# A change to a kernel

A Trainium2 kernel in Tile. Each change is traced through the code before it is run; then its result is given, and at the end why.

## The inputs

From the reference program:

~~~python
D_MODEL = 1024
BATCH = 1
SEQ = 256
DEPTH = 2
GRID_W = 64
CTX_LEN = 256
N_MIXERS = 2
D_FF = 4 * D_MODEL
CONV_WIDTH = 31
CONV_DIM = D_MODEL
MLSTM_INNER = 2 * D_MODEL
MLSTM_HEADS = 4
MLSTM_HEAD_DIM = MLSTM_INNER // MLSTM_HEADS
QKV_CONV_WIDTH = 5
CHUNK = 128
N_A = (DEPTH + 1) // 2
N_B = DEPTH // 2
ALPHA = (2 * DEPTH) ** 0.25
BETA = (8 * DEPTH) ** -0.25
LN_EPS = 1e-5
kernel_name = 'hybrid_conformer_mlstm_dit_block'
_drawn_inputs = setup_inputs
def setup_inputs(seed: int = 0) -> dict:
    key = jax.random.key(seed)
    ks = iter(jax.random.split(key, 48))
    def nrm(shape, scale):
        return jax.random.normal(next(ks), shape, jnp.float32) * scale
    D, E, H = D_MODEL, MLSTM_INNER, MLSTM_HEADS
    i_bias = nrm((N_B, 2, H), 0.1)
    f_bias = jnp.linspace(3.0, 6.0, H)[None, None, :] + nrm((N_B, 2, H), 0.1)
    b_gate = jnp.concatenate([i_bias[:, 0], f_bias[:, 0], i_bias[:, 1], f_bias[:, 1]], axis=-1)
    return {
        'x': nrm((BATCH, SEQ, D), 1.0),
        'c': nrm((BATCH, D), 1.0),
        'ctx': nrm((BATCH, CTX_LEN, D), 1.0),
        'c_ctx': nrm((D,), 1.0),
        'ada_w': nrm((DEPTH, D, 6 * D), 0.5 * D ** -0.5),
        'ada_b': nrm((DEPTH, 6 * D), 0.02),
        'ln1_g': 1.0 + nrm((DEPTH, D), 0.05),
        'ln1_b': nrm((DEPTH, D), 0.02),
        'ln2_g': 1.0 + nrm((DEPTH, D), 0.05),
        'ln2_b': nrm((DEPTH, D), 0.02),
        'mlp_w1': nrm((DEPTH, D, D_FF), D ** -0.5),
        'mlp_w2': nrm((DEPTH, D_FF, D), BETA * D_FF ** -0.5),
        'conv_w_pw1': nrm((N_A, D, 2 * CONV_DIM), D ** -0.5),
        'conv_b_pw1': nrm((N_A, 2 * CONV_DIM), 0.02),
        'conv_w_dw': nrm((N_A, CONV_WIDTH, CONV_DIM), CONV_WIDTH ** -0.5),
        'conv_b_dw': nrm((N_A, CONV_DIM), 0.02),
        'conv_ln_g': 1.0 + nrm((N_A, CONV_DIM), 0.05),
        'conv_ln_b': nrm((N_A, CONV_DIM), 0.02),
        'conv_w_pw2': nrm((N_A, CONV_DIM, D), BETA * CONV_DIM ** -0.5),
        'conv_b_pw2': nrm((N_A, D), 0.02),
        'ml_w_up': nrm((N_B, D, 2 * E), D ** -0.5),
        'ml_w_conv': nrm((N_B, QKV_CONV_WIDTH, E), QKV_CONV_WIDTH ** -0.5),
        'ml_b_conv': nrm((N_B, E), 0.02),
        'ml_w_q': nrm((N_B, E, E), E ** -0.5),
        'ml_w_k': nrm((N_B, E, E), E ** -0.5),
        'ml_w_v': nrm((N_B, E, E), E ** -0.5),
        'ml_w_gate': nrm((N_B, 3 * E, 4 * H), (3 * E) ** -0.5),
        'ml_b_gate': b_gate,
        'ml_w_o': nrm((N_B, E, 2 * E), E ** -0.5),
        'ml_b_o': nrm((N_B, 2 * E), 0.02),
        'ml_gn_g': 1.0 + nrm((N_B, E), 0.05),
        'ml_skip': 1.0 + nrm((N_B, E), 0.05),
        'ml_w_down': nrm((N_B, E, D), BETA * E ** -0.5),
    }
def setup_inputs(seed=0):
    import zlib
    import numpy as np
    out = dict(_drawn_inputs(seed))
    spreads = {}
    factors = {'ada_b': 3.146,
     'conv_b_pw1': 8.0,
     'conv_b_dw': 8.0,
     'conv_ln_g': 8.0,
     'conv_ln_b': 22.548,
     'conv_b_pw2': 8.0,
     'ml_b_conv': 8.0,
     'ml_b_o': 25.839,
     'ml_gn_g': 28.757,
     'ml_skip': 27.235}
    for name, (base, spread) in spreads.items():
        noise = np.random.default_rng([zlib.crc32(name.encode()), seed]).standard_normal(out[name].shape)
        drawn = base * np.exp(spread * noise) if base else spread * noise
        out[name] = __import__('jax').numpy.asarray(drawn.astype(out[name].dtype))
    for name, factor in factors.items():
        out[name] = (out[name] * factor).astype(out[name].dtype)
    return out
~~~

## The kernel

This version passes the check below. Parts that the changes do not touch are left out, as marked.

~~~python
from contextlib import ExitStack
import concourse.bass as bass
import concourse.tile as tile
from concourse import mybir
from concourse.masks import make_identity, make_lower_triangular, make_upper_triangular
from concourse._compat import with_exitstack
F32 = mybir.dt.float32
F32R = mybir.dt.float32r
BF16 = mybir.dt.bfloat16
I32 = mybir.dt.int32
AF = mybir.ActivationFunctionType
ALU = mybir.AluOpType
P = 128
D = 1024
DT = D // P
E = 2048
ET = E // P
FF = 4096
T = 512
C = 256
H = 4
DH = E // H
NTAP = 31
L = 128
QTAP = 5
ALPHA = 4.0 ** 0.25
EPS = 1e-5
NEG = -1e30
NW = 4
class Z:
    fd = [3, 6, 7]
    wq0 = 2
    pin0 = True
    nsilu = 2
    nz = 1
    pre4 = 1
    kw2 = 2
    preX = 1
# ... lines 39 to 45 stand in the diff
    ("ln1_g1", DT), ("ln1_b1", DT), ("ln2_g1", DT), ("ln2_b1", DT),
    ("b_pw1", 16), ("cln_g", DT), ("cln_b", DT), ("b_pw2", DT),
    ("b_conv", ET), ("w_conv", ET * QTAP), ("gn_g", ET), ("skip", ET),
    ("b_gate", 64),
]
_OFF = {}
_n = 0
for _name, _w in _VECS:
    _OFF[_name] = (_n, _w)
    _n += _w
NV = _n
SIN = [0.04908738521150206, -1.9713259752628328e-05, 2.375024666952367e-09, -1.362541721690793e-13,
# ... lines 58 to 64 stand in the diff
    con = ctx.enter_context(tc.tile_pool(name="con", bufs=1))
    wp = ctx.enter_context(tc.tile_pool(name="wp", bufs=1))
    tp = ctx.enter_context(tc.tile_pool(name="tp", bufs=1))
    xp = ctx.enter_context(tc.tile_pool(name="xp", bufs=1))
    pp = ctx.enter_context(tc.tile_pool(name="pp", bufs=1, space=PSUM))
    dp = ctx.enter_context(tc.tile_pool(name="dp", bufs=1, space=bass.MemoryType.DRAM))
    uid = [0]
    def nm(s):
        uid[0] += 1
        return f"{s}_{uid[0]}"
    def tmp(tag, dt=F32):
        return tp.tile([P, T], dt, tag=tag, name=nm(tag), bufs={"E": 4, "S": 2, "L": 2, "F": 1}[tag])
    def maker(pool, tag, bufs):
        def make(dt=F32):
            return pool.tile([P, T], dt, tag=tag, name=nm(tag), bufs=bufs)
        return make
    X = maker(xp, "x", DT)
    def psum(tag="mm"):
        return pp.tile([P, 512], F32, tag=tag, name=nm(tag), bufs={"mm": 3, "ln": 2, "fl": 1, "cv": 2}[tag])
    phase = []
    def open_pool(name):
        cm = tc.tile_pool(name=name, bufs=1)
        phase.append(cm)
        return cm.__enter__()
    def close_pool():
        phase.pop().__exit__(None, None, None)
    vecs = con.tile([P, NV], F32, name="vecs")
    nc.sync.dma_start(vecs, vecs_d)
    def V(name, i=0, n=1):
        o = _OFF[name][0]
        return vecs[:, o + i:o + i + n]
# ... lines 96 to 98 left out
    ident = con.tile([P, P], F32, name="ident")
    make_identity(nc, ident)
    ones = con.tile([P, P], F32, name="ones")
    nc.vector.memset(ones, 1.0)
    inv_h = con.tile([P, P], F32, name="inv_h")
    nc.vector.memset(inv_h, 1.0 / DH)
    inv_c = con.tile([P, 1], F32, name="inv_c")
    nc.vector.memset(inv_c, 1.0 / D)
    eps = con.tile([P, 1], F32, name="eps")
    nc.vector.memset(eps, EPS)
    fold = con.tile([P, 16], F32, name="fold")
    nc.vector.tensor_tensor(fold, ident[:, 0:16], ident[:, 32:48], op=ALU.add)
    for j in (2, 3):
        nc.vector.tensor_tensor(fold, fold, ident[:, 32 * j:32 * j + 16], op=ALU.add)
    foldg = con.tile([P, 16], F32, name="foldg")
    nc.vector.tensor_tensor(foldg, ident[:, 0:16], ident[:, 16:32], op=ALU.add)
    for j in range(2, 8):
        nc.vector.tensor_tensor(foldg, foldg, ident[:, 16 * j:16 * j + 16], op=ALU.add)
    def raw_load(src):
        raw = wp.tile([P, 2048], F32, tag="raw", name=nm("raw"), bufs=3)
        nc.sync.dma_start(raw[:, :src.shape[-1]], src)
        return raw
    def split(hi, lo, src):
        c = nc.scalar.copy(hi, src)
        nc.vector.tensor_tensor(lo, src, hi.bitcast(F32), op=ALU.subtract)
        return c.ins
    anchors = []
    def split_w(src, make=None):
        n = src.shape[-1]
        if make is not None:
            his, los = [], []
            for i in range(0, n, T):
                his.append(make(F32R))
                los.append(make(F32R))
                split(his[-1], los[-1], src[:, i:i + T])
            return his, los
        hi = wp.tile([P, 1024], F32R, tag="wh", name=nm("wh"), bufs=NW)[:, :n]
        lo = wp.tile([P, 1024], F32R, tag="wl", name=nm("wl"), bufs=NW)[:, :n]
        anchors.append(split(hi, lo, src))
        return hi, lo
    pin = [False]
    def mm3(ps, wh, wl, xh, xl, start, stop):
        a = nc.tensor.matmul(ps, wh, xh, start=start, stop=False)
        if pin[0]:
            tc.keep_in_program_order(a)
        nc.tensor.matmul(ps, wh, xl, start=False, stop=False)
        nc.tensor.matmul(ps, wl, xh, start=False, stop=stop)
    def mm3t(ps, xh, xl, wh, wl, start, stop):
        nc.tensor.matmul(ps, xh, wh, start=start, stop=False)
        nc.tensor.matmul(ps, xl, wh, start=False, stop=False)
        nc.tensor.matmul(ps, xh, wl, start=False, stop=stop)
    def kcol(w, kt):
        if isinstance(w[0], list):
            w, kt = (w[0][kt // 4], w[1][kt // 4]), kt % 4
        return w[0][:, kt * P:(kt + 1) * P], w[1][:, kt * P:(kt + 1) * P]
    def gemm(*a, **k):
        for _ in gemm_steps(*a, **k):
            pass
    def gemm_steps(w_ap, groups, rhs, n, epi, ko=0, pre=None):
# ... lines 158 to 163 left out
        pre = pre or {}
        raws = {}
        if ko:
            ws, pss = [], []
# ... lines 168 to 180 left out
        for gi, g in enumerate(groups):
# ... lines 182 to 184 left out
            pss = {m: psum()[:, :n] for m in ms}
            for kh in range(kh_n):
                raw = raws.get(g)
                for m in ms:
                    w = pre.get((g, kh, m))
                    if w is None:
                        if raw is None:
                            raw = raw_load(w_ap[g, kh])
# ... lines 193 to 201 left out
        for _ in gemm2_steps(*a, **k):
            pass
    def gemm2_steps(w_ap, groups, rhs, order, epi, keep, ko=0, pre=None):
        ws = dict(pre or {})
        raws = {}
# ... lines 207 to 213 left out
        for i, (s, sl) in enumerate(order):
            r = [(h_[:, sl], l_[:, sl]) for h_, l_ in rhs] if not isinstance(rhs, dict) else rhs[s]
            k0 = ko if i == 0 else 0
            if k0:
                pss = [psum("mm" if m < 3 else "cv")[:, :C] for m in range(k0)]
# ... lines 219 to 240 left out
    ada = [con.tile([P, 48, 2], F32, name=f"ada{l}") for l in range(2)]
    def ada_mm(ps, blocks, v=0, first=True, last=True):
        for kt in range(DT):
# ... lines 244 to 248 left out
    def ada_fold(sb, n, nu=1, tag="fl"):
        tr = psum(tag)
# ... lines 251 to 254 left out
    def ada_load(u):
        ts = []
        for half in range(2):
            raw = raw_load(ada_w[u, half])
            ts += [raw[:, i * 512:(i + 1) * 512] for i in range(4)]
        return ts
    class Ada:
        def __init__(self, u0, nu):
            self.u0, self.nu, self.n = u0, nu, 0
        def mm(self):
# ... lines 265 to 272 left out
        def end(self):
            nu, o = self.nu, _OFF["ada_b0"][0] + 4 * self.u0
            tr = ada_fold(self.sb, 512, nu)
# ... lines 276 to 298 left out
    def ad(l, s, which):
        i = ["sh1", "sc1", "g1", "sh2", "sc2", "g2"].index(which)
        return ada[l][:, i * DT:(i + 1) * DT, s]
    def comb(l, gname, bname, sc, sh, streams=(0, 1)):
        ca = con.tile([P, 2, DT], F32, name=nm("ca"))
        cb = con.tile([P, 2, DT], F32, name=nm("cb"))
# ... lines 305 to 309 left out
    def alpha_cols(gname, bname):
        t = con.tile([P, 2, DT], F32, name=nm("al"))
        nc.vector.tensor_scalar(t[:, 0, :], VA(gname), ALPHA, None, op0=ALU.mult)
        nc.vector.tensor_scalar(t[:, 1, :], VA(bname), ALPHA, None, op0=ALU.mult)
        return t
    LO, HI = slice(0, C), slice(C, T)
    HALVES = [(0, LO), (1, HI)]
    HALVES_D = [slice(0, 512), slice(512, D)]
    class Norm:
# ... lines 319 to 321 left out
        def add(self, t, pin=False):
# ... lines 323 to 338 left out
        def feed(self, t):
            if len(self.ts) == 4:
                self.mean()
            self.add(t)
            if len(self.ts) > 4:
                for x_ in self.ts[self.i:]:
                    self.shift(x_)
# ... lines 346 to 363 left out
        def finish(self):
            n, nb = self.n, self.n // P
            mu = self.col(self.acc, 1.0 / D)
            ms = self.col(self.s2, 1.0 / D)
            nc.vector.tensor_tensor(mu, mu, self.kc, op=ALU.subtract)
            m2 = con.tile([P, nb], F32, name=nm("lc"))
            nc.vector.tensor_tensor(m2, mu, mu, op=ALU.mult)
            nc.vector.tensor_tensor(ms, ms, m2, op=ALU.subtract)
            nc.scalar.activation(ms, ms, AF.Sqrt, bias=eps)
            rn = con.tile([P, 2 * nb], F32, name=nm("lc"))
            nc.vector.reciprocal(rn[:, :nb], ms)
            nc.vector.scalar_tensor_tensor(rn[:, nb:], mu, -1.0, rn[:, :nb], op0=ALU.mult, op1=ALU.mult)
            outp = []
            for i in range(0, 2 * nb, 4):
                dg = tmp("L")
                nc.vector.tensor_tensor(
                    dg.rearrange("p (b c) -> p b c", b=4),
                    ident.rearrange("p (o c) -> p o c", o=1).broadcast_to([P, 4, P]),
                    rn[:, i:i + 4].rearrange("p (b o) -> p b o", o=1).broadcast_to([P, 4, P]), op=ALU.mult)
                ps = psum("ln")
                nc.tensor.matmul(ps, ones, dg, start=True, stop=True)
                outp += [ps[:, j:j + n] for j in range(0, T, n)]
            self.rstd, self.nmr = outp
        def apply(self, f, sl=slice(None)):
            t = self.ts[f][:, sl]
            nc.vector.tensor_tensor(t, t, self.rstd[:, sl], op=ALU.mult)
            nc.vector.tensor_tensor(t, t, self.nmr[:, sl], op=ALU.add)
            return t
# ... lines 392 to 395 left out
        for _ in range(4):
# ... lines 397 to 401 left out
    def affine_half(hi, lo, src, s, ca, cb, f):
        t = tmp("S")[:, :C]
        for o_ in (hi, t):
            nc.scalar.activation(o_, src, AF.Identity, scale=ca[:, s, f:f + 1], bias=cb[:, s, f:f + 1])
        nc.vector.tensor_tensor(lo, t, hi.bitcast(F32), op=ALU.subtract)
    def affine_split(hi, lo, src, ca, cb, f):
        t = tmp("S")
        for s, sl in HALVES:
# ... lines 410 to 412 left out
        nc.vector.tensor_tensor(lo, t, hi.bitcast(F32), op=ALU.subtract)
    qa = open_pool("qa")
    U = maker(qa, "u", 3 * DT)
# ... lines 416 to 422 left out
    o0 = _OFF["ada_b0"][0]
    st = {}
    def start0(f):
        t = X()
        raw = raw_load(ada0_w[f])
# ... lines 428 to 431 left out
        ps = psum("fl")[:, :2 * P]
# ... lines 433 to 435 left out
        st[f] = wr, sb
    def start1(f):
        tr = ada_fold(st[f][1], 2 * P, tag="ln")
# ... lines 439 to 443 left out
        st[f] = split_w(st[f][0][:, 0:KO0 * P])
# ... lines 445 to 447 left out
    pin[0] = Z.pin0
# ... lines 449 to 455 left out
    pin[0] = False
# ... lines 457 to 483 left out
    for t_ in (tab[:, 0:3 * L], tab[:, 3 * L:5 * L]):
# ... lines 485 to 487 left out
        nc.vector.tensor_tensor(t_, t_, tz, op=ALU.add)
        nc.vector.scalar_tensor_tensor(tz, t_, -1.0, t_, op0=ALU.mult, op1=ALU.max)
        nc.vector.tensor_scalar(t_, tz, -1.0, L / 4, op0=ALU.mult, op1=ALU.add)
        nc.vector.tensor_tensor(sq_, t_, t_, op=ALU.mult)
# ... lines 492 to 494 left out
        nc.vector.scalar_tensor_tensor(t_, tz, SIN[0], t_, op0=ALU.add, op1=ALU.mult)
# ... lines 496 to 508 left out
    for h_ in range(2):
# ... lines 510 to 515 left out
    def gate_w(part, t):
        t3 = t.rearrange("p (k c) -> p k c", c=32)
        raw = raw_load(wg_d[part])
# ... lines 519 to 521 left out
    wgp = [gate_w(0, qa.tile([P, T], F32, name="wgq0")),
           con.tile([P, T], F32, name="wgq").rearrange("p (k c) -> p k c", c=32)]
    nc.gpsimd.memset(wgp[1], 0.0)
    wqs = []
    def wgq_step():
        kt = len(wqs)
# ... lines 528 to 531 left out
        raw = raw_load(wqT[kt])
# ... lines 533 to 544 left out
    A = padp.tile([P, 4, D], F32, name="A")
# ... lines 546 to 548 left out
    def pw1_epi(m, ps):
# ... lines 550 to 557 left out
        tr = psum("ln")
# ... lines 559 to 565 left out
        sl = slice(h * 512, (h + 1) * 512)
# ... lines 567 to 589 left out
        for i, g_ in enumerate((G1, G2)):
# ... lines 591 to 604 left out
    def token_norm(tt):
        mv = con.tile([P, 4], F32, name=nm("mv"))
# ... lines 607 to 613 left out
    def pre_pw2(g):
        raw = raw_load(pw2[g, 0])
# ... lines 616 to 634 left out
    cb = adp.tile([P, 2, D], F32, name="cb")
    hp = open_pool("hidp")
    HD = maker(hp, "hid", 2 * DT)
    lnp = norm_pair(maker(hp, "ln", 3))
    sact = {0: [], 1: []}
    def silu(s):
        for f in range(DT):
            if f % 2 == 0:
                tr = psum("ln")
            xn = tr[:, f % 2 * C:f % 2 * C + C]
# ... lines 645 to 655 left out
    for _ in silu(0):
# ... lines 657 to 659 left out
        nc.vector.tensor_tensor(gb[:, s, :], ad(0, s, "g1"), VA("b_pw2"), op=ALU.mult)
    for s, sl in HALVES:
# ... lines 662 to 665 left out
    def ln1_half(s, sl):
        lnp[s].finish()
        if not cab:
            cab.extend(comb(0, "ln1_g0", "ln1_b0", "sc2", "sh2"))
        for f in range(DT):
            xn = lnp[s].apply(f)
            if s == 0:
                uu.append((U(F32R), U(F32R)))
            affine_half(uu[f][0][:, sl], uu[f][1][:, sl], xn, s, *cab, f)
    def pw2_epi(m, ps, s, sl):
        nc.vector.scalar_tensor_tensor(x[m][:, sl], ps, ad(0, s, "g1")[:, m:m + 1], x[m][:, sl],
                                       op0=ALU.mult, op1=ALU.add)
        lnp[s].feed(x[m][:, sl])
        if m == 2 * 4 - 1:
            ln1_half(s, sl)
    side = silu(1)
    for _ in gemm2_steps(pw2, range(4), sact, HALVES, pw2_epi, HD, ko=4, pre=pre2):
        for _ in range(Z.nsilu):
            next(side, None)
    def mlp(w1, w2, uu, res, n, g2, feed, hmake, after, each1=None, each=None, keep=None, pre=None):
        def part(c):
            hid = {}
            def e1(m, ps, s=None, sl=slice(0, n)):
                r, q = tmp("E")[:, :ps.shape[-1]], tmp("E")[:, :ps.shape[-1]]
                nc.scalar.activation(r, ps, AF.Relu)
                nc.vector.tensor_tensor(q, r, r, op=ALU.mult)
                if m not in hid:
                    if n == T:
                        hid[m] = hmake(F32R), hmake(F32R)
                    else:
                        t = hmake(F32R)
                        hid[m] = t[:, :n], t[:, n:2 * n]
                split(hid[m][0][:, sl], hid[m][1][:, sl], q)
                if each1:
                    each1(c, m, s)
            groups = range(4 * c, 4 * c + 4)
            if keep and c == 0:
                gemm2(w1, groups[:3], uu, HALVES, e1, keep, ko=3)
                gemm(w1, groups[3:], uu, n, lambda m, ps: e1(m + 6, ps))
            else:
                gemm(w1, groups, uu, n, e1, ko=0 if c else 3 + Z.pre4 if pre else 3, pre=pre if c == 0 else None)
            after(c)
            def e2(m, ps, s=None, sl=slice(0, n)):
                for s_, g, sl_ in g2:
                    if s is None or s == s_:
                        p_ = ps if s is not None else ps[:, sl_]
                        nc.vector.scalar_tensor_tensor(res[m][:, sl_], p_, g[:, m:m + 1], res[m][:, sl_],
                                                       op0=ALU.mult, op1=ALU.add)
                if c == 3:
                    feed(m, s)
                if each:
                    each(c, m, s)
            hs = [hid[i] for i in range(8)]
            if keep and c == 3:
                gemm2(w2[c], range(4), hs, HALVES[::-1], e2, keep)
            else:
                gemm(w2[c], range(4), hs, n, e2, ko=Z.kw2)
        for c in range(4):
            part(c)
    al = alpha_cols("ln1_g0", "ln1_b0")
    def after0(c):
        if c == 0:
            for f in range(DT):
                nc.vector.tensor_scalar(x[f], x[f], al[:, 0, f:f + 1], al[:, 1, f:f + 1], op0=ALU.mult, op1=ALU.add)
    ada_g2, ada_n = Ada(10, 2), AdaRows(0, 48)
    nc.sync.dma_start(cb, cc_d.rearrange("(o s) c -> o s c", o=1).broadcast_to([P, 2, D]))
    for s_ in range(2):
        for h_ in HALVES_D:
            sg_ = tmp("E")
            nc.scalar.activation(sg_, cb[:, s_, h_], AF.Sigmoid)
            nc.vector.tensor_tensor(cb[:, s_, h_], cb[:, s_, h_], sg_, op=ALU.mult)
    def each1(c, m, s):
        if c == 0 and s != 0:
            if m in (3, 5):
                ada_g2.mm()
            elif m == 7:
                ada_g2.end()
        if c:
            ada_n.step()
    def each0(c, m, s):
# ... lines 746 to 752 stand in the diff
        if m == 7:
            lns[s].finish()
            if not cab1:
                ada_n.flush()
                cab1.extend(comb(1, "ln2_g0", "ln2_b0", "sc1", "sh1"))
            if s == 1:
                for _ in u1_half(s):
                    pass
    def u1_half(s):
        for f in range(DT):
            xn = lns[s].apply(f)
            t = U(F32R)
            affine_half(t[:, LO], t[:, HI], xn, s, *cab1, f)
            u1[s].append((t[:, LO], t[:, HI]))
            yield
    mlp(w1_0, w2_0, uu, x, T, [(s, ad(0, s, "g2"), sl) for s, sl in HALVES], feed0, HD, after0, each1, each0, keep=U)
    al = alpha_cols("ln2_g0", "ln2_b0")
    close_pool()
    close_pool()
    qc = open_pool("qc")
    XM = maker(qc, "xm", 16)
    def B(name):
        return qc.tile([P, 2, C + 4], F32, tag="pad", name=nm(name), bufs=4)
    v_dr = [dp.tile([P, 4, DH], F32, name=f"v_dr{h}") for h in range(H)]
    zs_dr = [dp.tile([P, 8, C], F32, name=f"zs_dr{h}") for h in range(H)]
    xc_dr = [dp.tile([P, 4, T], F32, name=f"xc_dr{m}") for m in range(4)]
    xl_dr = [dp.tile([P, 8, C], F32, name=f"xl_dr{m}") for m in range(2)]
    def z_epi(m, ps):
        sg = tmp("E")
# ... lines 782 to 799 stand in the diff
    def x_epi(m, ps):
        pad = B("pad5")
        nc.gpsimd.memset(pad[:, :, 0:2], 0.0)
        nc.gpsimd.memset(pad[:, :, C + 2:C + 4], 0.0)
        mid = pad[:, :, 2:C + 2]
        nc.scalar.copy(mid, s2_(ps))
        nc.scalar.dma_start(xl_dr[m // 8][:, m % 8, :], pad[:, 1, 2:C + 2])
        hi, lo = XM(F32R), (X if m % 2 else U)(F32R)
        nc.scalar.copy(hi, ps)
        nc.vector.tensor_tensor(s2_(lo), mid, s2_(hi.bitcast(F32)), op=ALU.subtract)
        xm.append((hi, lo))
        acc, sg = tmp("E"), tmp("E")
        nc.scalar.activation(s2_(acc), pad[:, :, 0:C], AF.Identity, scale=V("w_conv", m * QTAP), bias=V("b_conv", m))
        for k in range(1, QTAP):
            nc.vector.scalar_tensor_tensor(s2_(acc), pad[:, :, k:k + C], V("w_conv", m * QTAP + k), s2_(acc),
                                           op0=ALU.mult, op1=ALU.add)
        nc.scalar.activation(sg, acc, AF.Sigmoid)
        nc.vector.tensor_tensor(acc, acc, sg, op=ALU.mult)
        nc.scalar.dma_start(xc_dr[m // 4][:, m % 4, :], acc)
        sk = tmp("E")
        nc.scalar.mul(sk[:, :C], acc[:, HI], V("skip", m))
        nc.scalar.dma_start(zs_dr[m // 4][:, 4 + m % 4, :], sk[:, :C])
    gemm(up_x, range(8), u1, T, x_epi)
    gps = psum("cv")
    seen = set()
    def gate_acc(j, w, t, last=False):
        nc.tensor.matmul(gps[32 * j:32 * j + 32, :], w, t, start=j not in seen, stop=last,
                         tile_position=(0, 32 * j), skip_group_check=True)
        seen.add(j)
    wgv = gate_w(2, qc.tile([P, T], F32, name="wgv"))
    vts = []
    def v_epi(m, ps):
        vt = B("vt").rearrange("p a b -> p (a b)")[:, :T]
        nc.scalar.copy(vt, ps)
        vts.append(vt)
        flush()
        late.append(lambda: v_out(m, vt))
    def v_out(m, vt):
# ... lines 838 to 840 left out
        tr = psum("ln")
        for b in range(4):
            nc.tensor.transpose(tr[:, b * P:(b + 1) * P], vt[:, b * P:(b + 1) * P], ident)
        vk = tmp("E")
        nc.scalar.copy(vk, tr)
# ... lines 846 to 851 left out
    def xc_load(m0):
        rx = raw_load(xc_dr[m0 // 4].rearrange("p b c -> p (b c)"))
        make = U if m0 < 12 else XC
        for j in range(4):
            hi, lo = make(F32R), make(F32R)
            split(hi, lo, rx[:, j * T:(j + 1) * T])
            xcs.append((hi, lo))
    vstep = 0
    for _ in gemm_steps(wv, range(8), xm, T, v_epi):
# ... lines 861 to 868 left out
    XC, RR = maker(qd, "xc", 8), maker(qd, "rr", 4)
    rx = raw_load(wq[0, 0])
    preq = {(0, 0, m): split_w(rx[:, m * 1024:(m + 1) * 1024]) for m in (0, 1)}
# ... lines 872 to 874 left out
    nc.sync.dma_start(rk, wg_d[1].rearrange("p (k c) -> p k c", c=16))
    S = {}
    xcl = [(h_[:, HI], l_[:, HI]) for h_, l_ in xcs]
# ... lines 878 to 889 left out
    def pair(p):
# ... lines 891 to 906 left out
        for m in range(ET):
            if m % 2 == 0:
                raw = raw_load(wk[p, m // 2])
                ws = [split_w(raw[:, i * 1024:(i + 1) * 1024]) for i in range(2)]
# ... lines 911 to 917 left out
            if p == 1 and m % 4 == 2:
                rx = raw_load(xc_dr[m // 4].rearrange("p b c -> p (b c)"))
# ... lines 920 to 938 left out
    def decay(_):
# ... lines 940 to 957 left out
        nc.scalar.activation(ex, fa, AF.Exp, scale=-1.0)
# ... lines 959 to 1003 left out
    rx = raw_load(wo[0, 0, 0])
# ... lines 1005 to 1010 left out
    qe = open_pool("qe")
# ... lines 1012 to 1016 left out
    XL, OG, PW = maker(qe, "xl", ET), maker(qe, "og", 13), maker(qe, "pw", 14)
    BO, ES = [lambda n_=n_, w_=w_, b_=b_: qe.tile([P, 2, w_], F32, tag=n_, name=nm(n_), bufs=b_) for n_, w_, b_ in (("bo", DH, 1), ("es", C, 2))]
    BLK = [slice(0, P), slice(P, C)]
    pw = {}
    def weights(h):
        es = ES()
        short = PW(F32R)
        for d in range(2):
# ... lines 1025 to 1028 left out
            for i, b in enumerate(blocks[d]):
# ... lines 1030 to 1042 left out
                if q1 - q0 == C:
                    t = PW(F32R)
                    hi, lo = t[:, LO], t[:, HI]
                else:
                    hi, lo = short[:, 2 * d * P:(2 * d + 1) * P], short[:, (2 * d + 1) * P:(2 * d + 2) * P]
# ... lines 1048 to 1056 left out
        for d in range(2):
            for t in range(2):
                nc.tensor.matmul(den[:, 2 * d + t:2 * d + t + 1], es[:, d, BLK[t]], ones[:, 0:1], start=True, stop=True)
        rden[h] = rd = con.tile([P, 2, 2], F32, name=nm("rden"))
# ... lines 1061 to 1065 left out
        nc.vector.reciprocal(rd, rd)
    xls = []
    for i in range(2):
        rx = raw_load(xl_dr[i].rearrange("p b c -> p (b c)"))
        for j in range(8):
            t = XL(F32R)
            split(t[:, LO], t[:, HI], rx[:, j * C:(j + 1) * C])
            xls.append((t[:, LO], t[:, HI]))
    og, yy, rden = {}, {}, {}
    def gate_o(h):
        bo = BO()
        nc.sync.dma_start(bo, bo_d[h:h + 1].broadcast_to([P, 2 * DH]).rearrange("p (d c) -> p d c", d=2))
        for d in range(2):
            pss = [psum() for _ in range(2)]
            for q in range(4):
                ws = preo if (h, d, q) == (0, 0, 0) else None
                if ws is None:
                    raw = raw_load(wo[h, d, q])
                for i in range(2):
                    w = ws[i] if ws else split_w(raw[:, i * 1024:(i + 1) * 1024])
                    for t in range(2):
                        for k in range(2):
                            kt = 4 * q + 2 * i + k
                            sl = slice(k * 512, (k + 1) * 512)
                            mm3t(pss[t], xls[kt][0][:, BLK[t]], xls[kt][1][:, BLK[t]], w[0][:, sl], w[1][:, sl],
                                 kt == 0, kt == ET - 1)
                        if q == 3 and i == 1:
                            og[h, d, t] = o_ = OG()
                            nc.vector.tensor_tensor(o_, pss[t], bo[:, d, :], op=ALU.add)
                            nc.scalar.activation(o_, o_, AF.Sigmoid)
                    yield
    def attend(h):
        rv = raw_load(v_dr[h].rearrange("p b c -> p (b c)"))
        vs = [split_w(rv[:, i * 1024:(i + 1) * 1024]) for i in range(2)]
        yield
        st_, mv = con.tile([P, 2, 6], F32, name=nm("gst")), con.tile([P, 2, 4], F32, name=nm("gmv"))
        hs = []
        for t in range(2):
            for d in range(2):
                ps = psum("cv")
                bl = [b for b in blocks[d] if rng[d, b][0] <= t * P < rng[d, b][1]]
                for i, b in enumerate(bl):
                    hi, lo = pw[h, d, b]
                    sl = slice(t * P - rng[d, b][0], t * P - rng[d, b][0] + P)
                    vh, vl = [v_[:, (b % 2) * DH:(b % 2 + 1) * DH] for v_ in vs[b // 2]]
                    mm3t(ps, hi[:, sl], lo[:, sl], vh, vl, i == 0, i == len(bl) - 1)
                o_ = og[h, d, t]
                nc.vector.scalar_tensor_tensor(o_, ps, rden[h][:, d, t:t + 1], o_, op0=ALU.mult, op1=ALU.mult)
                yield
            hj = og[h, 0, t]
            nc.vector.tensor_tensor(hj, hj, og[h, 1, t], op=ALU.add)
            nc.vector.bn_stats(st_[:, t, :], hj)
            nc.vector.bn_aggr(mv[:, t, 0:2], st_[:, t, :])
            hs.append(hj)
            yield
        rz = raw_load(zs_dr[h].rearrange("p b c -> p (b c)"))
        nc.scalar.activation(mv[:, :, 2:3], mv[:, :, 1:2], AF.Sqrt, bias=eps)
        nc.vector.reciprocal(mv[:, :, 2:3], mv[:, :, 2:3])
        nc.vector.scalar_tensor_tensor(mv[:, :, 3:4], mv[:, :, 0:1], -1.0, mv[:, :, 2:3], op0=ALU.mult, op1=ALU.mult)
        yield
        for t in range(2):
            nc.scalar.activation(hs[t], hs[t], AF.Identity, scale=mv[:, t, 2:3], bias=mv[:, t, 3:4])
        yield
        yy[h] = []
        for jp in range(2):
            tr = psum("ln")
            for jj in range(2):
                j = 2 * jp + jj
                for t in range(2):
                    nc.tensor.transpose(tr[:, jj * C + t * P:jj * C + (t + 1) * P], hs[t][:, j * P:(j + 1) * P], ident)
            y = og[h, 1, jp]
            for jj in range(2):
                j, sl = 2 * jp + jj, slice(jj * C, (jj + 1) * C)
                nc.vector.scalar_tensor_tensor(y[:, sl], tr[:, sl], V("gn_g", 4 * h + j), rz[:, (4 + j) * C:(5 + j) * C],
                                               op0=ALU.mult, op1=ALU.add)
            nc.vector.tensor_tensor(y, y, rz[:, 2 * jp * C:2 * (jp + 1) * C], op=ALU.mult)
            hi, lo = OG(F32R), OG(F32R)
# ... lines 1143 to 1175 stand in the diff
            acc_ += per
            while acc_ >= 1:
                acc_ -= 1
# ... lines 1179 to 1215 stand in the diff
    return w.reshape(k // 1024, 8, P, o // 256, 2, P).transpose(3, 0, 2, 4, 1, 5).reshape(o // 256, k // 1024, P, 2048)
def _cols(v):
    return v.reshape(-1, P).T
def _layout(np, i):
    g = {k: np.asarray(v) for k, v in i.items()}
    a = {}
    a["xT"] = np.concatenate([g["ctx"][0], g["x"][0]], axis=0).T
    vec = {
        "c_ctx": _cols(g["c_ctx"]), "c": _cols(g["c"][0]),
        "b_pw1": _cols(g["conv_b_pw1"][0]),
        "cln_g": _cols(g["conv_ln_g"][0]), "cln_b": _cols(g["conv_ln_b"][0]),
        "b_pw2": _cols(g["conv_b_pw2"][0]), "b_conv": _cols(g["ml_b_conv"][0]),
        "w_conv": g["ml_w_conv"][0].T.reshape(ET, P, QTAP).transpose(1, 0, 2).reshape(P, ET * QTAP),
        "gn_g": _cols(g["ml_gn_g"][0]), "skip": _cols(g["ml_skip"][0]),
        "b_gate": np.tile(g["ml_b_gate"][0], (P, 4)),
    }
    for l in range(2):
        vec[f"ada_b{l}"] = _cols(g["ada_b"][l])
        for n in ("ln1_g", "ln1_b", "ln2_g", "ln2_b"):
            vec[f"{n}{l}"] = _cols(g[n][l])
    a["vecs_d"] = np.concatenate([vec[n] for n, _ in _VECS], axis=1)
    a["wdw_d"] = np.concatenate([g["conv_w_dw"][0], g["conv_b_dw"][0][None]], axis=0)
    aw = g["ada_w"].reshape(2, DT, P, 6 * D)
    a["ada_w"] = aw[0].reshape(2, 4, P, 12, 512).transpose(3, 0, 2, 1, 4).reshape(12, 2, P, 2048)
    a["ada1_w"] = g["ada_w"][1].T.reshape(24, 2, P, D).transpose(0, 2, 1, 3).reshape(24, P, 2 * D)
    a["cc_d"] = np.stack([g["c_ctx"], g["c"][0]])
    a["ada0_w"] = aw[0, :, :, :2 * D].reshape(DT, P, 2, DT, P).transpose(3, 1, 0, 2, 4).reshape(DT, P, 2048)
    a["wg_d"] = g["ml_w_gate"][0].reshape(3, ET, P, 16).transpose(0, 2, 1, 3).reshape(3, P, 256)
    pw1 = g["conv_w_pw1"][0].reshape(D, 2, DT, P).transpose(0, 2, 1, 3)[:, :, ::-1, :].reshape(D, 2 * D)
    a["pw1a"] = pw1[:, :512].reshape(DT, P, 512)
    a["pw1"] = _blocks(pw1[:, 512:])
# ... lines 1247 to 1253 stand in the diff
    a["wo"] = g["ml_w_o"][0].reshape(4, 4, P, 2, H, DH).transpose(4, 3, 0, 2, 1, 5).reshape(H, 2, 4, P, 2048)
    a["bo_d"] = g["ml_b_o"][0].reshape(2, H, DH).transpose(1, 0, 2).reshape(H, 2 * DH)
# ... lines 1256 to 1264 stand in the diff
    import concourse.bacc as _bacc
    import concourse.tile as _tile
    from concourse import mybir as _mybir
    from concourse.bass_utils import run_bass_kernel_spmd as _run
    nc = _bacc.Bacc("TRN2", target_bir_lowering=False, num_devices=1)
    arrays, args = _layout(_np, inputs), []
# ... lines 1271 to 1278 stand in the diff
~~~

## The check

Each version is built for the chip and then run in the instruction-level simulator with its race detector on. The run must end, and the outputs must be finite and agree with the reference within bounds. A version can fail by a data race, a semaphore race, a deadlock, NaN or inf, wrong values, a read of memory that it has not written, or a refusal by the build. The simulator fills memory that was never written with NaN and refuses most reads of bytes that still belong to an earlier tile. Tile gives a tile its slot at its first write; tiles of one tag take their slots in the order in which the code first writes them, while other ready work may be reordered; a deadlock over slots is found when the kernel is built.

## Change 1, to the kernel above

~~~diff
--- before.py
+++ after.py
@@ -39,7 +39,7 @@
     pipeS = 1
     apsum = 'mm'
     dpsum = 'mm'
-    att = [['o0', 'G0 W0 W1', 2], ['o1', 'A0 W2', 1.6], ['o2', 'A1 W3 D0', 2.1], ['o3', 'A2', 1], ['D1 D2', 'A3', 1.2], ['D3', '', 0]]
+    att = [['o0', 'G0 W0 W1', 2], ['o1', 'A0 W2', 1.6], ['o2', 'A1 W3', 1.6], ['o3', 'A2', 1], ['D0 D1 D2', 'A3', 1.2]]
 _VECS = [
     ("c_ctx", DT), ("c", DT), ("ada_b0", 48), ("ada_b1", 48),
     ("ln1_g0", DT), ("ln1_b0", DT), ("ln2_g0", DT), ("ln2_b0", DT),
@@ -58,7 +58,7 @@
        4.5547093986116045e-18, -9.525127885874304e-23]
 MAGIC = 1.5 * 2.0 ** 23
 @with_exitstack
-def hybrid_kernel(ctx: ExitStack, tc: tile.TileContext, xT, vecs_d, cc_d, wdw_d, ada0_w, ada_w, ada1_w, wg_d, pw1a, pw1, pw2, w1_0, w2_0,
+def hybrid_kernel(ctx: ExitStack, tc: tile.TileContext, xT, vecs_d, cc_d, rows_d, wdw_d, ada0_w, ada_w, ada1_w, wg_d, pw1a, pw1, pw2, w1_0, w2_0,
                   w1_1, w2_1, up_x, up_z, wv, wo, bo_d, wk, wq, wqT, wdown, out):
     nc = tc.nc
     PSUM = bass.MemoryType.PSUM
@@ -746,7 +746,7 @@
         if c < 3:
             ada_n.step()
     lns = norm_pair(maker(hp, "ln", 3))
-    cab1, u1, hl = [], {0: [], 1: []}, []
+    cab1, u1 = [], {0: [], 1: []}
     def feed0(m, s):
         sl = HALVES[s][1]
         lns[s].feed(x[m][:, sl])
@@ -782,18 +782,33 @@
         nc.scalar.activation(sg[:, :C], ps, AF.Sigmoid)
         nc.vector.tensor_tensor(sg[:, C:], ps, sg[:, :C], op=ALU.mult)
         nc.scalar.dma_start(zs_dr[m // 4][:, m % 4, :], sg[:, C:])
+    g_dr = [dp.tile([D], F32, name=f"g_dr{i}") for i in range(2)]
+    for i, o in enumerate((2 * DT, 5 * DT)):
+        nc.scalar.dma_start(g_dr[i].rearrange("(f p) -> p f", p=P), ada[1][:, o:o + DT, 1])
+    hl = [[xp.tile([P, T], F32, name=f"hl{t}{h_}") for h_ in range(2)] for t in range(2)]
+    def rows():
+        for h_ in range(2):
+            fm = []
+            for f in range(4 * h_, 4 * h_ + 4):
+                if f % 2 == 0:
+                    fm.append(tmp("E"))
+                nc.vector.tensor_scalar(fm[-1][:, f % 2 * C:f % 2 * C + C], x[f][:, HI], al[:, 0, f:f + 1],
+                                        al[:, 1, f:f + 1], op0=ALU.mult, op1=ALU.add)
+            yield
+            for t in range(2):
+                tr = psum("ln")
+                for j in range(4):
+                    nc.tensor.transpose(tr[:, j * P:(j + 1) * P], fm[j // 2][:, j % 2 * C + t * P:j % 2 * C + (t + 1) * P],
+                                        ident)
+                nc.scalar.copy(hl[t][h_], tr)
+            yield
     side = u1_half(0)
+    side2 = rows()
     for i, _ in enumerate(gemm_steps(up_z, range(8), u1[1], C, z_epi, ko=3)):
-        if i % Z.nz == 0:
-            next(side, None)
-    for _ in side:
-        pass
-    for f in range(0, DT, 2):
-        t = xp.tile([P, T], F32, name=f"hl{f}")
-        for i in range(2):
-            nc.vector.tensor_scalar(t[:, i * C:(i + 1) * C], x[f + i][:, HI], al[:, 0, f + i:f + i + 1],
-                                    al[:, 1, f + i:f + i + 1], op0=ALU.mult, op1=ALU.add)
-            hl.append(t[:, i * C:(i + 1) * C])
+        next(side if i < DT else side2, None)
+    for s_ in (side, side2):
+        for _ in s_:
+            pass
     xm = []
     def s2_(t):
         return t.rearrange("p (s t) -> p s t", s=2)
@@ -1143,33 +1158,53 @@
             split(hi, lo, y)
             yy[h] += [(hi[:, sl], lo[:, sl]) for sl in (LO, HI)]
             yield
-    g1 = ad(1, 1, "g1")
-    t_ = [X(), X()]
-    ln = Norm(C, [t_[0][:, LO], t_[0][:, HI], t_[1][:, LO]])
-    def down(h, tag):
+    st1, mv1 = con.tile([P, 2, 2, 6], F32, name="st1"), con.tile([P, 2, 3], F32, name="mv1")
+    dacc = {}
+    def down(h):
+        if h == 0:
+            for t in range(2):
+                for h_ in range(2):
+                    dacc[t, h_] = psum("fl" if t and h_ else "mm")
+            for h_ in range(2):
+                g1r.append(PW())
+                nc.sync.dma_start(g1r[h_], row(g_dr[0][h_ * T:(h_ + 1) * T]))
+        last = h == H - 1
+        ws = []
         for q in range(2):
             raw = raw_load(wdown[h, q])
-            for i in range(4):
-                if i % 2 == 0:
-                    w = split_w(raw[:, i * 512:i * 512 + 1024])
-                m = 4 * q + i
-                ps = psum(tag)[:, :C]
-                pin[0] = h == H - 1 and m == 7
-                for kt in range(4):
-                    mm3(ps, *kcol(w, (i % 2) * 4 + kt), *yy[h][kt], kt == 0, kt == 3)
-                pin[0] = False
-                nc.vector.scalar_tensor_tensor(hl[m], ps, g1[:, m:m + 1], hl[m], op0=ALU.mult, op1=ALU.add)
-                if h == H - 1:
-                    ln.feed(hl[m])
-                yield
+            for i in range(2):
+                w = split_w(raw[:, i * D:(i + 1) * D], XL if last else None)
+                ws.append(w if last else tuple([v_[:, h_ * T:(h_ + 1) * T] for h_ in range(2)] for v_ in w))
+                if not last:
+                    kt = 2 * q + i
+                    for t in range(2):
+                        for h_ in range(2):
+                            down_mm(h, kt, t, h_, ws[kt])
+                    yield
+        if last:
+            for t in range(2):
+                for h_ in range(2):
+                    for kt in range(4):
+                        down_mm(h, kt, t, h_, ws[kt])
+                    tm, r = tmp("E"), hl[t][h_]
+                    nc.vector.tensor_tensor(tm, dacc[t, h_], g1r[h_], op=ALU.mult)
+                    nc.vector.tensor_tensor(r, r, tm, op=ALU.add)
+                    nc.vector.bn_stats(st1[:, t, h_, :], r)
+                    yield
+    def down_mm(h, kt, t, h_, w):
+        yh, yl = yy[h][kt]
+        mm3t(dacc[t, h_], yh[:, BLK[t]], yl[:, BLK[t]], w[0][h_], w[1][h_], h == 0 and kt == 0, h == H - 1 and kt == 3)
+    def row(src):
+        return src.rearrange("(o c) -> o c", o=1).broadcast_to([P, src.shape[0]])
+    def root(mv, st):
+        nc.vector.bn_aggr(mv[:, 0:2], st.rearrange("p h c -> p (h c)"))
+        nc.scalar.activation(mv[:, 2:3], mv[:, 1:2], AF.Sqrt, bias=eps)
+        nc.vector.reciprocal(mv[:, 2:3], mv[:, 2:3])
+    g1r = []
     def chain(names):
         for n_ in names.split():
-            if n_[0] == "D":
-                yield from down(int(n_[1]), "mm" if main_is_down else "fl")
-            else:
-                yield from dict(G=decay, W=weights, o=gate_o, A=attend)[n_[0]](int(n_[1]))
+            yield from dict(G=decay, W=weights, o=gate_o, A=attend, D=down)[n_[0]](int(n_[1]))
     for main, side, per in Z.att:
-        main_is_down = main[0] == "D"
         side = chain(side)
         acc_ = 0.0
         for _ in chain(main):
@@ -1179,37 +1214,118 @@
                 next(side, None)
         for _ in side:
             pass
-    pre1 = {}
+    pre1 = []
     for g_ in range(2):
         rx = raw_load(w1_1[g_, 0])
-        for m in range(2 * g_, min(2 * g_ + 2, 3 + Z.pre4)):
-            pre1[m] = split_w(rx[:, (m % 2) * 1024:(m % 2 + 1) * 1024])
-    ln.finish()
+        for m in range(2):
+            pre1.append(split_w(rx[:, m * 1024:(m + 1) * 1024]))
+    trs = []
+    last = down(H - 1)
+    for t in range(2):
+        for h_ in range(2):
+            next(last)
+        root(mv1[:, t], st1[:, t])
+        if t == 0:
+            trs = [psum(n_) for n_ in ("ln", "ln", "cv", "cv")]
+        for h_ in range(2):
+            nc.vector.tensor_scalar(hl[t][h_], hl[t][h_], mv1[:, t, 0:1], mv1[:, t, 2:3], op0=ALU.subtract, op1=ALU.mult)
+            for j in range(4):
+                f = 4 * h_ + j
+                nc.tensor.transpose(trs[f // 2][:, f % 2 * C + t * P:f % 2 * C + (t + 1) * P],
+                                    hl[t][h_][:, j * P:(j + 1) * P], ident)
+    for _ in last:
+        pass
     close_pool()
     ca, cb = comb(1, "ln1_g1", "ln1_b1", "sc2", "sh2", (1,))
-    al = alpha_cols("ln1_g1", "ln1_b1")
     qf = open_pool("qf")
-    U, HD = maker(qf, "u", DT), maker(qf, "hid", 2 * DT)
+    U, HD = maker(qf, "u", DT), maker(qf, "hid", 8)
     u2 = []
     for f in range(DT):
-        xn = ln.apply(f)
-        t, y = U(F32R), tmp("S")[:, :C]
-        nc.scalar.activation(t[:, LO], xn, AF.Identity, scale=ca[:, 1, f:f + 1], bias=cb[:, 1, f:f + 1])
-        nc.vector.tensor_scalar(y, xn, ca[:, 1, f:f + 1], cb[:, 1, f:f + 1], op0=ALU.mult, op1=ALU.add)
-        nc.vector.tensor_tensor(t[:, HI], y, t.bitcast(F32)[:, LO], op=ALU.subtract)
-        u2.append((t[:, LO], t[:, HI]))
-    def after1(c):
-        if c == 0:
-            for f in range(DT):
-                nc.vector.tensor_scalar(hl[f], hl[f], al[:, 0, f:f + 1], al[:, 1, f:f + 1], op0=ALU.mult, op1=ALU.add)
-    ln = Norm(C, [t[:, :C] for t in [qf.tile([P, T], F32, name=f"ln{i}") for i in range(3)]])
-    mlp(w1_1, w2_1, u2, hl, C, [(1, ad(1, 1, "g2"), slice(0, C))], lambda m, s: ln.feed(hl[m]), HD, after1, pre=pre1)
-    ln.finish()
-    for f in range(DT):
-        xn = ln.apply(f)
-        t = tmp("E")[:, :C]
-        nc.scalar.activation(t, xn, AF.Identity, scale=V("ln2_g1", f), bias=V("ln2_b1", f))
-        nc.sync.dma_start(out[f * P:(f + 1) * P, :], t)
+        t = U(F32R)
+        affine_half(t[:, LO], t[:, HI], trs[f // 2][:, f % 2 * C:f % 2 * C + C], 1, ca, cb, f)
+        u2.append(t)
+    rws = [qf.tile([P, D], F32, name=f"row{i}") for i in range(5)]
+    for r, src in zip(rws, [rows_d[i] for i in range(4)] + [g_dr[1]]):
+        nc.sync.dma_start(r, row(src))
+    ln1g, ln1b, ln2g, ln2b, g2r = rws
+    hid = {}
+    def up_mm(ps, w, kt):
+        wh, wl = kcol(w, kt)
+        a = lambda stop: nc.tensor.matmul(ps, wh, u2[kt], start=kt == 0, stop=stop)
+        b = lambda: nc.tensor.matmul(ps[:, LO], wl, u2[kt][:, LO], start=False, stop=False)
+        if kt < DT - 1:
+            a(False)
+            b()
+        else:
+            b()
+            a(True)
+    def up_out(m, ps):
+        q = tmp("E")
+        nc.scalar.copy(q[:, HI], ps[:, HI])
+        nc.vector.tensor_tensor(q[:, LO], ps[:, LO], q[:, HI], op=ALU.add)
+        nc.vector.scalar_tensor_tensor(q[:, HI], q[:, LO], 0.0, q[:, LO], op0=ALU.max, op1=ALU.mult)
+        hid[m] = t = HD(F32R)
+        split(t[:, LO], t[:, HI], q[:, HI])
+    raws = {}
+    def weights1(m):
+        if m % 2 == 0:
+            raws["u"] = raw_load(w1_1[m // 2, 0])
+        return split_w(raws["u"][:, m % 2 * D:(m % 2 + 1) * D])
+    def weights2(j):
+        if j % 2 == 0:
+            raws["d"] = raw_load(w2_1[j // 2])
+        return split_w(raws["d"][:, j % 2 * D:(j % 2 + 1) * D])
+    def up(m):
+        w, ps = weights1(m), psum()
+        for kt in range(DT):
+            up_mm(ps, w, kt)
+        up_out(m, ps)
+    NF = FF // P
+    facc = {}
+    def fin_mm(j, t, h_, w):
+        sl = slice(h_ * T, (h_ + 1) * T)
+        mm3t(facc[t, h_], hid[j][:, t * P:(t + 1) * P], hid[j][:, C + t * P:C + (t + 1) * P], w[0][:, sl], w[1][:, sl],
+             j == 0, j == NF - 1)
+    def dn(j):
+        w = weights2(j)
+        for t in range(2):
+            for h_ in range(2):
+                fin_mm(j, t, h_, w)
+    pss = [psum("fl" if m == 3 else "mm") for m in range(4)]
+    for kt in range(DT):
+        for m in range(4):
+            up_mm(pss[m], pre1[m], kt)
+    for m in range(4):
+        up_out(m, pss[m])
+    for t in range(2):
+        for h_ in range(2):
+            facc[t, h_] = psum("cv" if t else "ln")
+    for m in range(4, NF, 2):
+        up(m)
+        up(m + 1)
+        dn(m - 4)
+        dn(m - 3)
+        if m == 6:
+            for t in range(2):
+                for h_ in range(2):
+                    r, sl = hl[t][h_], slice(h_ * T, (h_ + 1) * T)
+                    nc.vector.scalar_tensor_tensor(r, r, ALPHA, ln1g[:, sl], op0=ALU.mult, op1=ALU.mult)
+                    nc.vector.scalar_tensor_tensor(r, ln1b[:, sl], ALPHA, r, op0=ALU.mult, op1=ALU.add)
+    ws = [weights2(j) for j in range(NF - 4, NF)]
+    for t in range(2):
+        for h_ in range(2):
+            for j in range(NF - 4, NF):
+                fin_mm(j, t, h_, ws[j - NF + 4])
+            tm, r, sl = tmp("E"), hl[t][h_], slice(h_ * T, (h_ + 1) * T)
+            nc.vector.tensor_tensor(tm, facc[t, h_], g2r[:, sl], op=ALU.mult)
+            nc.vector.tensor_tensor(r, r, tm, op=ALU.add)
+            nc.vector.bn_stats(st1[:, t, h_, :], r)
+        root(mv1[:, t], st1[:, t])
+        for h_ in range(2):
+            r, sl, o_ = hl[t][h_], slice(h_ * T, (h_ + 1) * T), tmp("E")
+            nc.vector.scalar_tensor_tensor(r, r, mv1[:, t, 0:1], ln2g[:, sl], op0=ALU.subtract, op1=ALU.mult)
+            nc.vector.scalar_tensor_tensor(o_, r, mv1[:, t, 2:3], ln2b[:, sl], op0=ALU.mult, op1=ALU.add)
+            nc.sync.dma_start(out[t * P:(t + 1) * P, sl], o_)
     close_pool()
 def _blocks(w):
     k, o = w.shape
@@ -1247,7 +1363,9 @@
     a["pw2"] = _blocks(g["conv_w_pw2"][0])
     for l in range(2):
         a[f"w1_{l}"] = _blocks(g["mlp_w1"][l])
-        a[f"w2_{l}"] = np.stack([_blocks(g["mlp_w2"][l][c * D:(c + 1) * D]) for c in range(4)])
+    a["w2_0"] = np.stack([_blocks(g["mlp_w2"][0][c * D:(c + 1) * D]) for c in range(4)])
+    a["w2_1"] = g["mlp_w2"][1].reshape(16, 2, P, D).transpose(0, 2, 1, 3).reshape(16, P, 2 * D)
+    a["rows_d"] = np.stack([g[n][1] for n in ("ln1_g", "ln1_b", "ln2_g", "ln2_b")])
     a["up_x"] = _blocks(g["ml_w_up"][0][:, :E])
     a["up_z"] = _blocks(g["ml_w_up"][0][:, E:])
     a["wv"] = _blocks(g["ml_w_v"][0])
@@ -1256,9 +1374,9 @@
     a["wk"] = (g["ml_w_k"][0].T.reshape(2, 2, 4, P, 8, 2, P).transpose(0, 4, 3, 1, 5, 2, 6).reshape(2, 8, P, 2048))
     a["wq"] = _blocks(g["ml_w_q"][0])
     a["wqT"] = g["ml_w_q"][0].T.reshape(ET, P, E)
-    a["wdown"] = (g["ml_w_down"][0].reshape(H, 4, P, 2, 4, P).transpose(0, 3, 2, 4, 1, 5).reshape(H, 2, P, 2048))
+    a["wdown"] = g["ml_w_down"][0].reshape(H, 2, 2, P, D).transpose(0, 1, 3, 2, 4).reshape(H, 2, P, 2 * D)
     return {k: np.ascontiguousarray(v) for k, v in a.items()}
-_NAMES = ["xT", "vecs_d", "cc_d", "wdw_d", "ada0_w", "ada_w", "ada1_w", "wg_d", "pw1a", "pw1", "pw2", "w1_0", "w2_0", "w1_1", "w2_1", "up_x",
+_NAMES = ["xT", "vecs_d", "cc_d", "rows_d", "wdw_d", "ada0_w", "ada_w", "ada1_w", "wg_d", "pw1a", "pw1", "pw2", "w1_0", "w2_0", "w1_1", "w2_1", "up_x",
           "up_z", "wv", "wo", "bo_d", "wk", "wq", "wqT", "wdown"]
 def kernel(**inputs):
     import numpy as _np
@@ -1271,8 +1389,8 @@
     for name in _NAMES:
         arr = arrays[name]
         args.append(nc.dram_tensor(name, arr.shape, _mybir.dt.from_np(arr.dtype), kind="ExternalInput").ap())
-    o = nc.dram_tensor("out_0", (D, C), _mybir.dt.float32, kind="ExternalOutput").ap()
+    o = nc.dram_tensor("out_0", (C, D), _mybir.dt.float32, kind="ExternalOutput").ap()
     with _tile.TileContext(nc) as tc:
         hybrid_kernel(tc, *args, o)
     r = _run(nc, [{n: arrays[n] for n in _NAMES}], core_ids=[0])
-    return _np.ascontiguousarray(r.results[0]["out_0"].T).reshape(1, C, D)
+    return _np.ascontiguousarray(r.results[0]["out_0"]).reshape(1, C, D)
~~~

### Trace

1. The hunks in order.
 - `Z.att`: D0 moves out of the o2 phase; the last phase becomes `'D0 D1 D2'` beside `A3`. It touches the order of the tags `og`, `mm`, `pw`, `wh`.
 - Signature: adds `rows_d`.
 - `cab1, u1`: drops the list `hl`.
 - After `z_epi`: DRAM `g_dr`, four `hl` tiles [128, 512], generator `rows()` on tags `E` and `ln`.
 - Down projection: `dacc` in three `mm` banks and one `fl`; last-head weights in `XL`; `g1r` in `PW`.
 - Tail: `pre1`, transposes into `ln`/`cv`, a token-major MLP with `facc` in `ln`/`cv`, and `hid` in 8 slots.
 - Host: layouts of `w2_1`, `rows_d`, `wdown`, and output (C, D).

2. `rows()`. For each `h_`, `fm` gets two `E` tiles of [128, 512], each holding two feature tiles of 256 tokens. The transpose source `fm[j // 2][:, j % 2 * C + t * P: ...]` is 128 wide, and j = 3, t = 1 ends at 256+256 = 512. The copy fills `hl[t][h_]` completely. `al` was rebound to ln2_g0/ln2_b0 before this point, and rows read x after layer 0 ended. Both generators are drained after the z gemm, so `hl` has its writer.

3. `g_dr` is filled with `ada[1][:, o:o + DT, 1]`. Offset 16 is g1 and 40 is g2, by the order in `ad`. DRAM order is f*128+p, the natural feature order, and the later `row(...)` reads match it. Tile tracks the write and the read through the tile `g_dr[i]`.

4. Layout of the down weights. `reshape(H, 2, 2, P, D)` transposed (0,1,3,2,4) puts row block kt = 2q+i at columns i*1024. `raw[:, i * D:(i + 1) * D]` takes exactly that. The start flag is on h = 0, kt = 0 and the stop on h = 3, kt = 3, one accumulation group per bank, so no second start clears another group's bits.

5. Does the new phase order keep the `og` tag within its slots? The pool line is `maker(qe, "og", 13)`, unchanged. Writers of the tag: `og[h, d, t] = o_ = OG()` in `gate_o`, four per head, and `hi, lo = OG(F32R), OG(F32R)` in `attend`, two per `jp`, four per head, kept in `yy[h]` until `down(h)`.
 Phase o0: four tiles, `og[0]`.
 Phase o1 with A0: afterwards `og[1]` (4) and `yy[0]` (4) are alive, 8.
 Phase o2 with A1 at 1.6: step 4 writes two `og[2]` tiles, 10 alive. `attend` has yields 1 (loads), 2-4 (t = 0), 5-7 (t = 1), 8, 9, then 10 and 11 for jp. After main step 7 the side has made 11 steps (7*1.6 = 11.2). jp = 0 takes hi and lo, 12, then frees `og[1,1,0]`, 11; jp = 1 takes two, 13, then `og[1,1,1]` and both `hj` tiles go, leaving 10. Step 8 writes the last two, 12. This phase fits.

6. Phase o3 with A2 at rate 1. Alive at its start: `yy[0]` 4, `yy[1]` 4, `og[2]` 4, total 12, since D0 no longer runs in the o2 phase. Main step 4 (d = 0, q = 3) reaches `OG()` for t = 0: slot 13. For t = 1 it needs a fourteenth. Which release can come first?
 - `og[2,0,t]` is `hj`, read by the transposes of both jp, so its last read is in jp = 1.
 - `og[2,1,jp]` becomes `y`, whose last read is `split(hi, lo, y)`. That needs new `og` slots for hi and lo, written in the code after `og[3,0,1]`, so they cannot take a slot ahead of it. The jp = 1 pair stands later still, though the transposes themselves need only `ln`.
 For `hj`, the jp = 1 transposes need another `ln` tile: does that free a slot without hi/lo?

7. Following that question: the jp = 1 transposes write another `tr = psum("ln")`, of which there are two. The jp = 0 tile is read by the `scalar_tensor_tensor` lines into y = `og[2,1,0]`, needing no new slot; jp = 1 likewise writes `og[2,1,1]`. So if A2 instructions run ahead of the blocked ones, both `hj` tiles, `og[2,0,0]` and `og[2,0,1]`, can be released with no hi/lo. Step 6 listed the releases too pessimistically: two slots can come free. Then `og[3,0,1]` takes one, and `og[3,1,0]` the other. The count is now yy0 4, yy1 4, `og[2,1,*]` 2, `og[3]` 3, total 13.

8. Next is `og[3,1,1]`, slot fourteen again. `og[2,1,0]` and `og[2,1,1]` wait for splits into hi/lo, which come after `og[3,1,1]` in the tag. `og[3,*]` wait for A3, whose hi/lo are later still; its hj transposes read the sum with `og[3,1,t]`. For t = 0, `og[3,0,0]` is read by the jp transposes, whose y is `og[3,1,jp]`, and rstd/mean come after both t, so all need `og[3,1,1]`. Only `yy[0]` or `yy[1]` remain, freed by D0 or D1.

9. Can D0 run ahead? Its first matmul writes `dacc[0,0]`, a `mm` tile, and with `dacc[0,1]` and `dacc[1,0]` it needs all three `mm` banks; the tag has `"mm": 3`. Those tiles stay open through D3. Freeing any `yy[0]` tile takes matmuls into all four `dacc` banks, as `down_mm` runs over t and h_ for each kt. The bank of `pss[1]` of o3, d = 1 is released only after `tensor_tensor(o_, pss[t], bo...)` writes `og[3,1,1]`, the blocked write. Two banks remain for three tiles, so `dacc[1,0]` gets none and no `yy[0]` tile loses its last reader. D1 adds into the same tiles. The cycle is closed: `og[3,1,1]` waits for `yy[0]`, `yy[0]` for `dacc[1,0]`, `dacc[1,0]` for the bank that `og[3,1,1]` must drain.

10. Would the earlier order have broken at the same count? There D0 stood before o3, so `yy[0]` was gone; with `yy[1]`, `og[2]`, `og[3]` there were 12, and the releases of the `og[2]` tiles supplied the rest. Thirteen sufficed, and the difference is exactly four tiles.

11. Remaining places. Last `down`: 4 splits of 4 `XL` tiles are 16 of 16, after the xls readers. `pre1` takes 4 of 4 `wh`. `up_mm` starts a whole bank at kt = 0 and adds `wl` to LO only. `hid` peaks at 8 of 8 at m = 6. `facc` follows the reads of `trs`. `w2_1` columns match `weights2`. The GpSimd engine gains no PSUM operand.

12. Weighing: the arithmetic and layouts traced hold, while the slot cycle at `og[3,1,1]` does not depend on timing and would be met at the build, before any value is computed. The forecast is a deadlock over slots.

Verdict before the run: it deadlocks (chance of passing: 10 in 100).

### Result

The version deadlocked.

~~~text
DeadlockException: Deadlock detected!
Tile og_2029_12921 (needed by I-12923, InstTensorTensor from kernel.py::123) is waiting for a slot of tag 'og' of pool 'qe' (bufs=13); all of that tag's slots are held by og_1847_11944, og_1848_11945, og_1850_11956, og_1851_11957, og_1932_12403, og_1933_12404, og_1935_12415, og_1936_12416, og_1981_12643, og_1982_12652, og_2017_12857, og_2018_12866, og_2028_12920.
Tile mm_2051_13045 (needed by I-13061, InstMatmult from kernel.py::147) is waiting for a slot of tag 'mm' of pool 'pp' (bufs=3); all of that tag's slots are held by mm_2020_12874, mm_2021_12875, mm_2050_13044.
Tile wh_2076_13162 (needed by I-13164, InstTensorCopy from kernel.py::122) is waiting for a slot of tag 'wh' of pool 'wp' (bufs=4); all of that tag's slots are held by wh_2057_13054, wh_2064_13080, wh_2070_13111, wh_2073_13141.
Tile raw_2088_13263 (needed by I-13264, InstDMACopy from kernel.py::119) is waiting for a slot of tag 'raw' of pool 'wp' (bufs=3); all of that tag's slots are held by raw_2075_13160, raw_2082_13222, raw_2085_13240.
If the tiles on a line above must be live at the same time, raise bufs= for their tag or give some of them another tag.
  line 1393, in kernel: with _tile.TileContext(nc) as tc:
~~~

## Trying a fix

Steps 8 and 9 found this: og_2029 is `og[3, 1, 1]`, slot fourteen of 13, and mm_2051 is `dacc[1, 0]`, behind mm_2020 and mm_2021. A repair must let A2 retire its y tiles without `og`; tag `x` likely lies idle after W3.

~~~diff
--- before.py
+++ after.py
@@ -1155,5 +1155,6 @@
                                                op0=ALU.mult, op1=ALU.add)
             nc.vector.tensor_tensor(y, y, rz[:, 2 * jp * C:2 * (jp + 1) * C], op=ALU.mult)
-            hi, lo = OG(F32R), OG(F32R)
+            make = X if h == 2 else OG
+            hi, lo = make(F32R), make(F32R)
             split(hi, lo, y)
             yy[h] += [(hi[:, sl], lo[:, sl]) for sl in (LO, HI)]
~~~

With `yy[2]` in four of the eight `x` slots, both A2 splits can run and release `og[2, 1, 0]` and `og[2, 1, 1]`. Then `yy[0]`, `yy[1]` and three `og[3]` tiles make 11, so `og[3, 1, 1]` is the twelfth and drains its `mm` bank for D0. No space is added. The risk is a left-out line that keeps more than four `x` tiles alive past W3, or a hidden fault in the new tail. Chance of passing: 77 in 100.

The patched version passed the check.

The run confirms that four `x` slots for `yy[2]` break the cycle and that layouts and tail pass the check; it was not run on a chip. The patch cures the fault and keeps the change whole, at the price of four `x` slots. That they were idle was a guess at left-out lines. "og_2029 is `og[3, 1, 1]`": it is A2's first `lo`. "mm_2051 is `dacc[1, 0]`": `dacc[0, 1]`. "must" is too strong: by the `og` count, moving `yy[0]` to another tag would also free slots.

## Why change 1 failed

Tiles of one tag take slots in code order, as the statement of the check says; `og` has 13.

`gate_o` yields once per `i`, 16 times a head, so `og[3,0,*]` come at main step 8 and `og[3,1,*]` at step 16. `attend(2)` reaches its first `hi, lo` at side step 10, between them. With both `og[2,0,t]` released, the holders are `yy[0]` 4, `yy[1]` 4, `og[2,1,*]` 2, `og[3,0,*]` 2 and `hi` 1, which is 13. The `lo` of the same `split` gets none.

At that point only `down(0)` can free a slot. It needs all three `mm` banks, and both `pss` tiles of `gate_o(3)`, d = 1, hold two: their evacuation writes `og[3,1,*]`, queued behind `lo`. So the cycle closes.

Before the change `D0` ran beside `o2` and released `yy[0]`, so `o3` began with 8 tiles, and each `down` step took its `mm` or `fl` bank only briefly.

On a chip. The build stops while the instructions are being ordered, so no program exists and nothing reaches a chip.

The trace in hindsight. Steps 6 and 9 decided it: `yy[0]` kept by the later `D0`, and `dacc` starved of `mm` banks. The blocked tile was wrong. Step 5, "step 4 writes two `og[2]` tiles": step 8, after both jp of `A1`; that phase holds at most 10 before step 8, not "13". "Step 8 writes the last two": step 16 does. Step 6, "Main step 4": 8. Step 7, "`og[3,1,0]` the other": `hi` takes it, so "`og[3]` 3" is 2 plus `hi`. Step 8, hi/lo "come after `og[3,1,1]`": before `og[3,1,0]`; the blocked tile is `lo`. Step 9, "Two banks remain": one, and `dacc[0,1]` waits. Step 11, "8 of 8" at m = 6: 6 in code order. Step 12 repeats `og[3,1,1]`.

To carry over. When a consumer is moved later among interleaved generators, count the yields by indentation, list the tag's tiles in true write order at each step, and check whether the consumer that frees slots needs PSUM banks held by a blocked producer.
